# Compact per-head storage of the recurrent scan state, with matching matmuls, and paired PSUM tiles for the `w2` and `a2` projections in scan preparation

A Trainium2 kernel in Tile, reviewed for correctness before it was run.

## The reference

~~~python
import jax, jax.numpy as jnp
from jax import lax
import numpy as np
D_MODEL = 1024
BATCH = 1
SEQ = 512
DEPTH = 1
DEC_BATCH = 1
DEC_SEQ = 1024
PAST_LEN = 128
D_POOL = D_MODEL // 2
D_RWKV = D_MODEL - D_POOL
POOL_WINDOWS = (2, 4, 8, 16)
N_POOL_GROUPS = len(POOL_WINDOWS)
POOL_GROUP = D_POOL // N_POOL_GROUPS
HEAD_DIM = 64
N_HEADS = D_RWKV // HEAD_DIM
R_DECAY = 64
R_AAA = 64
R_GATE = 160
N_DIR = 2
D_FF = 2816
P_RWKV = 3 * D_RWKV + N_DIR * R_DECAY + N_DIR * R_AAA + R_GATE
P_IN = D_POOL + P_RWKV
N_MOD = 9
RMS_EPS = 1e-6
GN_EPS = 64e-5
L2_EPS = 1e-12
kernel_name = "hybrid_pool_rwkv7_macaron_encoder"
def rmsnorm(x, g):
    x32 = x.astype(jnp.float32)
    y = x32 * lax.rsqrt(jnp.mean(x32 * x32, axis=-1, keepdims=True) + RMS_EPS) * g.astype(jnp.float32)
    return y.astype(x.dtype)
def modulate(h, shift, scale):
    return h * (1 + scale) + shift
def swiglu(h, w1, w3, w2):
    return (jax.nn.silu(h @ w1) * (h @ w3)) @ w2
def token_shift(z, mu):
    prev = jnp.pad(z[:, :-1], ((0, 0), (1, 0), (0, 0)))
    nxt = jnp.pad(z[:, 1:], ((0, 0), (0, 1), (0, 0)))
    return z + (0.5 * (prev + nxt) - z) * mu
def pool_mixer(z, pool_w, pool_scale):
    B, T, _ = z.shape
    z = z.astype(jnp.float32)
    cs = jnp.concatenate([jnp.zeros((B, 1, D_POOL), jnp.float32), jnp.cumsum(z, axis=1)], axis=1)
    t = jnp.arange(T)
    outs = []
    for gi, win in enumerate(POOL_WINDOWS):
        sl = slice(gi * POOL_GROUP, (gi + 1) * POOL_GROUP)
        lo = jnp.clip(t - win // 2, 0, T)
        hi = jnp.clip(t + win // 2, 0, T)
        csg = cs[..., sl]
        wsum = jnp.take(csg, hi, axis=1) - jnp.take(csg, lo, axis=1)
        count = (hi - lo).astype(jnp.float32)[None, :, None]
        outs.append(wsum / count - z[..., sl])
    p = jnp.stack(outs, axis=2)
    p = jnp.einsum('btgc,gcd->btgd', p, pool_w.astype(jnp.float32))
    return p.reshape(B, T, D_POOL) * pool_scale.astype(jnp.float32)
def wkv_scan(r, decay, k, v, kk, a, reverse):
    B, T, H, N = r.shape
    xs = tuple(jnp.moveaxis(t_, 1, 0) for t_ in (r, decay, k, v, -kk, kk * a))
    def step(S, inp):
        r_t, w_t, k_t, v_t, na_t, b_t = inp
        sa = jnp.einsum('bhvk,bhk->bhv', S, na_t)
        S = S * w_t[:, :, None, :] + sa[..., None] * b_t[:, :, None, :] + v_t[..., None] * k_t[:, :, None, :]
        y = jnp.einsum('bhvk,bhk->bhv', S, r_t)
        return S, y
    S0 = jnp.zeros((B, H, N, N), jnp.float32)
    _, y = lax.scan(step, S0, xs, reverse=reverse)
    return jnp.moveaxis(y, 0, 1)
def rwkv7_mixer(z, w0, w2, a0, a2, g2, k_k, k_a, r_k, lnx_g, lnx_b):
    B, T, _ = z.shape
    f32 = jnp.float32
    z = z.astype(f32)
    hd = lambda t_: t_.reshape(t_.shape[:-1] + (N_HEADS, HEAD_DIM))
    r = hd(z[..., 0:D_RWKV])
    k = hd(z[..., D_RWKV:2 * D_RWKV])
    v = hd(z[..., 2 * D_RWKV:3 * D_RWKV])
    o = 3 * D_RWKV
    zw = (z[..., o:o + R_DECAY], z[..., o + R_DECAY:o + 2 * R_DECAY])
    o += 2 * R_DECAY
    za = (z[..., o:o + R_AAA], z[..., o + R_AAA:o + 2 * R_AAA])
    o += 2 * R_AAA
    zg = z[..., o:o + R_GATE]
    kkh = hd(k_k.astype(f32))
    kah = hd(k_a.astype(f32))
    rkh = hd(r_k.astype(f32))
    kk = k * kkh
    kk = kk / jnp.maximum(jnp.sqrt(jnp.sum(kk * kk, axis=-1, keepdims=True)), L2_EPS)
    ys = []
    bonus = []
    for d in range(N_DIR):
        w_log = -jax.nn.softplus(-(w0[d].astype(f32) + jnp.tanh(zw[d]) @ w2[d].astype(f32))) - 0.5
        decay = hd(jnp.exp(-jnp.exp(w_log)))
        a = hd(jax.nn.sigmoid(a0[d].astype(f32) + za[d] @ a2[d].astype(f32)))
        k_d = k * (1 + (a - 1) * kah)
        ys.append(wkv_scan(r, decay, k_d, v, kk, a, reverse=(d == 1)))
        bonus.append(jnp.sum(r * k_d * rkh, axis=-1, keepdims=True) * v)
    y = ys[0] + ys[1]
    mean = jnp.mean(y, axis=-1, keepdims=True)
    var = jnp.mean(jnp.square(y - mean), axis=-1, keepdims=True)
    y = (y - mean) * lax.rsqrt(var + GN_EPS) * hd(lnx_g.astype(f32)) + hd(lnx_b.astype(f32))
    g = jax.nn.sigmoid(zg) @ g2.astype(f32)
    return (y + bonus[0] + bonus[1]).reshape(B, T, D_RWKV) * g
def encoder_layer(x, c, ada_w, ada_b, n1_pre, n1_post, f1_w1, f1_w3, f1_w2,
                  nm_pre, nm_post, w_in, shift_mu, pool_w, pool_scale,
                  w0, w2, a0, a2, g2, k_k, k_a, r_k, lnx_g, lnx_b, w_out,
                  n2_pre, n2_post, f2_w1, f2_w3, f2_w2):
    B = x.shape[0]
    mod = (jax.nn.silu(c) @ ada_w + ada_b).reshape(B, N_MOD, D_MODEL)[:, :, None, :]
    h = modulate(rmsnorm(x, n1_pre), mod[:, 0], mod[:, 1])
    x = x + 0.5 * mod[:, 2] * rmsnorm(swiglu(h, f1_w1, f1_w3, f1_w2), n1_post)
    h = modulate(rmsnorm(x, nm_pre), mod[:, 3], mod[:, 4])
    z = h @ w_in
    zp = z[..., :D_POOL]
    zr = token_shift(z[..., D_POOL:], shift_mu)
    m = jnp.concatenate([pool_mixer(zp, pool_w, pool_scale),
                         rwkv7_mixer(zr, w0, w2, a0, a2, g2, k_k, k_a, r_k, lnx_g, lnx_b)], axis=-1)
    m = m.astype(x.dtype) @ w_out
    x = x + mod[:, 5] * rmsnorm(m, nm_post)
    h = modulate(rmsnorm(x, n2_pre), mod[:, 6], mod[:, 7])
    x = x + 0.5 * mod[:, 8] * rmsnorm(swiglu(h, f2_w1, f2_w3, f2_w2), n2_post)
    return x
def encoder_trunk(x, c, params):
    for i in range(DEPTH):
        x = encoder_layer(x, c, *[p[i] for p in params])
    return x
def setup_inputs(seed: int = 0) -> dict:
    key = jax.random.key(seed)
    ks = iter(jax.random.split(key, 48))
    f32 = jnp.float32
    nrm = lambda shape, scale: scale * jax.random.normal(next(ks), shape, f32)
    L, D, F = DEPTH, D_MODEL, D_FF
    return {
        "x_prompt": nrm((BATCH, SEQ, D), 1.0),
        "x_sample": nrm((DEC_BATCH, DEC_SEQ, D), 1.0),
        "c_prompt": nrm((BATCH, D), 1.0),
        "c_sample": nrm((DEC_BATCH, D), 1.0),
        "ada_w": nrm((L, D, N_MOD * D), 0.5 * D ** -0.5),
        "ada_b": nrm((L, N_MOD * D), 0.01),
        "n1_pre": 1.0 + nrm((L, D), 0.05),
        "n1_post": 1.0 + nrm((L, D), 0.05),
        "f1_w1": nrm((L, D, F), D ** -0.5),
        "f1_w3": nrm((L, D, F), D ** -0.5),
        "f1_w2": nrm((L, F, D), F ** -0.5),
        "nm_pre": 1.0 + nrm((L, D), 0.05),
        "nm_post": 1.0 + nrm((L, D), 0.05),
        "w_in": nrm((L, D, P_IN), D ** -0.5),
        "shift_mu": jax.random.uniform(next(ks), (L, P_RWKV), f32),
        "pool_w": nrm((L, N_POOL_GROUPS, POOL_GROUP, POOL_GROUP), POOL_GROUP ** -0.5),
        "pool_scale": 1.0 + nrm((L, D_POOL), 0.1),
        "w0": -1.0 + nrm((L, N_DIR, D_RWKV), 0.5),
        "w2": nrm((L, N_DIR, R_DECAY, D_RWKV), R_DECAY ** -0.5),
        "a0": nrm((L, N_DIR, D_RWKV), 0.5),
        "a2": nrm((L, N_DIR, R_AAA, D_RWKV), 0.5 * R_AAA ** -0.5),
        "g2": nrm((L, R_GATE, D_RWKV), R_GATE ** -0.5),
        "k_k": 0.85 + nrm((L, D_RWKV), 0.05),
        "k_a": 1.0 + nrm((L, D_RWKV), 0.05),
        "r_k": nrm((L, D_RWKV), 0.5),
        "lnx_g": 1.0 + nrm((L, D_RWKV), 0.05),
        "lnx_b": nrm((L, D_RWKV), 0.01),
        "w_out": nrm((L, D, D), D ** -0.5),
        "n2_pre": 1.0 + nrm((L, D), 0.05),
        "n2_post": 1.0 + nrm((L, D), 0.05),
        "f2_w1": nrm((L, D, F), D ** -0.5),
        "f2_w3": nrm((L, D, F), D ** -0.5),
        "f2_w2": nrm((L, F, D), F ** -0.5),
    }
def reference(x_prompt, x_sample, c_prompt, c_sample, ada_w, ada_b, n1_pre, n1_post, f1_w1, f1_w3, f1_w2,
              nm_pre, nm_post, w_in, shift_mu, pool_w, pool_scale,
              w0, w2, a0, a2, g2, k_k, k_a, r_k, lnx_g, lnx_b, w_out,
              n2_pre, n2_post, f2_w1, f2_w3, f2_w2):
    params = (ada_w, ada_b, n1_pre, n1_post, f1_w1, f1_w3, f1_w2,
              nm_pre, nm_post, w_in, shift_mu, pool_w, pool_scale,
              w0, w2, a0, a2, g2, k_k, k_a, r_k, lnx_g, lnx_b, w_out,
              n2_pre, n2_post, f2_w1, f2_w3, f2_w2)
    y_prompt = encoder_trunk(x_prompt, c_prompt, params)
    y_sample = encoder_trunk(x_sample, c_sample, params)
    return (y_prompt, y_sample)
_drawn_inputs = setup_inputs
def setup_inputs(seed=0):
    import zlib
    import numpy as np
    out = dict(_drawn_inputs(seed))
    spreads = {}
    factors = {'ada_b': 4.013,
     'n1_pre': 4.813,
     'n1_post': 6.992,
     'nm_pre': 2.693,
     'nm_post': 3.946,
     'pool_scale': 13.205,
     'w2': 3.737,
     'k_k': 64.0,
     'k_a': 4.307,
     'lnx_g': 64.0,
     'lnx_b': 64.0,
     'n2_pre': 5.64,
     'n2_post': 7.981,
     'w0': 6.266}
    for name, (base, spread) in spreads.items():
        noise = np.random.default_rng([zlib.crc32(name.encode()), seed]).standard_normal(out[name].shape)
        drawn = base * np.exp(spread * noise) if base else spread * noise
        out[name] = __import__('jax').numpy.asarray(drawn.astype(out[name].dtype))
    for name, factor in factors.items():
        out[name] = (out[name] * factor).astype(out[name].dtype)
    return out
~~~

## The kernel before

This version passed the check below.

Parts that the change does not touch are left out, as marked.

~~~python
import math
from contextlib import ExitStack
import concourse.bass as bass
import concourse.tile as tile
from concourse import mybir
from concourse.masks import make_identity
from concourse._compat import with_exitstack
F32 = mybir.dt.float32
F32R = mybir.dt.float32r
I32 = mybir.dt.int32
AF = mybir.ActivationFunctionType
ALU = mybir.AluOpType
PSUM = bass.MemoryType.PSUM
DRAM = bass.MemoryType.DRAM
P = 128
D = 1024
KT = D // P
DFF = 2816
NF = DFF // P
TB = 512
L = 64
NC = TB // L
DECAY_C = math.exp(-0.5)
RMS_EPS = 1e-6
GN_EPS = 64e-5
L2_EPS = 1e-12
WINDOWS = (2, 4, 8, 16)
PAD = 8
AFTER_STATE = 200
AFTER_OTHER = 400
CHAIN_LEAD = 300
PRIO_INV, PRIO_PREP, PRIO_POST, PRIO_NORM, PRIO_ZFIN = -0.5, -0.5, 0.8, 0, 0.9
POOL_LATE = 4000
OUT_AT = 7
PIPE_LEAD = -300
GO, WAIT, CHAIN, PIPE = -1.0, -2.0, -3.0, -4.0
class Estimate:
    EXP = "Exp"
    def __init__(self):
        self.free = dict.fromkeys("VSGTY", 0.0)
        self.seen, self.rings, self.whole = {}, {}, set()
        self.last, self.table, self.moved = 0.0, None, 0.0
    def ring(self, t, key, bufs, whole=False):
        r = self.rings.setdefault(key, [])
        name = t.tensor.name
# ... lines 46 to 58 left out
    def box(self, ap):
# ... lines 60 to 62 left out
        a = ap.ap
        ps = abs(a[0][0]) if len(a) > 1 else 1 << 40
        p0, f0 = divmod(ap.offset, ps)
        f1 = f0
        for st, n in list(a)[1:]:
# ... lines 68 to 150 left out
def encoder_kernel(ctx, tc, x_prompt, x_sample, c_prompt, c_sample, ada_w, ada_b, n1_pre, n1_post,
# ... lines 152 to 156 left out
    V, S, G, T, SY = (Queue(est, *q) for q in (("V", nc.vector), ("S", nc.scalar), ("G", nc.gpsimd), ("T", nc.tensor),
# ... lines 158 to 163 left out
    cp = ctx.enter_context(tc.tile_pool(name="const", bufs=1))
    mp = ctx.enter_context(tc.tile_pool(name="main", bufs=1))
    pm = ctx.enter_context(tc.tile_pool(name="pmain", bufs=1, space=PSUM))
    ps = ctx.enter_context(tc.tile_pool(name="pside", bufs=1, space=PSUM))
    dp = ctx.enter_context(tc.tile_pool(name="scratch", bufs=1, space=DRAM))
    def ct(shape, dt=F32, name="c"):
        n = nm(name)
        return cp.tile(shape, dt, name=n, tag=n)
    def dt_(shape, name="d"):
        n = nm(name)
        return dp.tile(shape, F32, name=n, tag=n)
    def mt(shape, tag, bufs, dt=F32, pool=None):
        return est.ring((pool or mp).tile(shape, dt, name=nm(tag), tag=tag, bufs=bufs), (id(pool), tag), bufs)
    def pt(shape, tag, bufs, pool=None):
        return est.ring((pool or pm).tile(shape, F32, name=nm(tag), tag=tag, bufs=bufs), (id(pool), tag), bufs, True)
# ... lines 179 to 218 left out
    def until(f):
        while f() > est.free["T"] + 100:
            yield (f(),)
    def banks(n=1):
        yield from until(lambda: est.slot((id(ps), "sM"), 2, n))
    def pick():
        now = est.free["T"]
# ... lines 226 to 230 left out
    def has(*k):
        return lambda: all(x in flags for x in k)
    def mm(out, lhsT, rhs, start=True, stop=True):
        T.matmul(out, lhsT, rhs, start=start, stop=stop, skip_group_check=True)
    def tr(out, in_, ident_):
# ... lines 236 to 273 left out
    G.memset(edge, 1.0)
    for gi, w in enumerate(WINDOWS):
        for i in range(w // 2):
            G.memset(edge[:, gi, 0, i:i + 1], float(w) / float(w // 2 + i))
# ... lines 278 to 284 left out
    rows_in(rowsC, 8, c_sample[0], 8, S)
    pc_ = pt([P, TB], "y", 2)
    tr(pc_[:, 0:16], rowsC[0:16, :], ident[0:16, 0:16])
    S.activation(sc.rearrange("p k b -> p b k"), pc_[:, 0:16].rearrange("p (b k) -> p b k", b=2), AF.Silu)
# ... lines 289 to 301 left out
    def vector_loads():
# ... lines 303 to 308 left out
        todo += [(rowsA, 72 + 8 * i, v[0], 8) for i, v in
                 enumerate((n1_pre, n1_post, nm_pre, nm_post, n2_pre, n2_post))]
        todo += [(rowsB, 0, shift_mu[0, 0:15 * P], 15), None, (rowsB, 16, pool_scale[0], 4)]
        todo += [(rowsB, 20 + 8 * i, v[0].rearrange("d q -> (d q)"), 8) for i, v in enumerate((w0, a0))]
        todo += [(rowsB, 36 + 4 * i, v[0], 4) for i, v in enumerate((k_k, k_a, r_k, lnx_g, lnx_b))]
        for i, x in enumerate(todo):
            if x is None:
                SY.dma_start(rowsB[15:16, 0:32], shift_mu[0:1, 15 * P:15 * P + 32])
# ... lines 317 to 328 left out
    def vectors():
        rowsA, rowsB = vrows
        pv = pt([P, TB], "y", 2)
        tr(pv[:, 0:P], rowsB, ident)
        tr(pv[:, P:2 * P], rowsA, ident)
# ... lines 334 to 364 left out
    def ada_gen(pool, groups, lag, hook=None):
# ... lines 366 to 377 left out
        small = vector_loads() if hook else None
        for i, (g, kt) in enumerate(items):
            load(i + 2)
            if small:
                next(small, None)
            nch = 4 if g < 4 else 2
            if kt == 0:
                po = pt([P, TB], "s0", 1, pool=ps)
            t = tiles.pop(i)
            yield from until(lambda: est.ready(t))
            for j in range(nch):
                mm(po[32 * j:32 * j + 2, :], sc[:, kt, :], t[:, j * TB:(j + 1) * TB],
                   start=(kt == 0), stop=(kt == KT - 1))
            if hook and i == 6:
                hook()
            yield GO if not lag else float(lag)
            if kt == KT - 1:
# ... lines 395 to 402 left out
                yield WAIT
                pq = pt([P, TB], "s1", 1, pool=ps)
                for i4 in range(4):
                    tr(pq[:, i4 * P:(i4 + 1) * P], mr[:, i4 * P:(i4 + 1) * P], ident)
                msl = slice(16 * g, 16 * g + 4 * nch)
                V.tensor_tensor(modp[0][:, msl, :].rearrange("p (j i) b -> p j i b", i=4),
                                pq.rearrange("p (i j q) -> p j i q", i=4, j=4)[:, 0:nch, :, 0:2],
# ... lines 410 to 414 left out
    class WStream:
# ... lines 416 to 425 left out
        def split(self, upto):
            while self.ns <= min(upto, len(self.items) - 1):
# ... lines 428 to 434 left out
                E = G if g_ < now + POOL_LATE or g_ < v_ else V
# ... lines 436 to 447 left out
    def ffn_items(w1, w3, w2):
# ... lines 449 to 452 left out
        for c in range(NF // 2 - 1):
            u = up(2 * c) + up(2 * c + 1)
            if c:
                dn = down(c - 1)
                for e, at in enumerate((5, 7, 9, 11) if c == 1 else (2, 4, 7, 10)):
                    u.insert(at, dn[e])
            it += u
# ... lines 460 to 465 left out
    NAHEAD = 5
# ... lines 467 to 503 left out
    class Sumsq:
# ... lines 505 to 519 left out
        def finish(self):
            self.flush()
            pr = pt([P, TB], "y", 2)
            for j in range(4):
                mm(pr[:, j:j + 1], self.acc[:, j * P:(j + 1) * P], ones_col)
            ms = mt([P, 16], "ms", 2)
            V.tensor_scalar(ms[:, 0:4], pr[:, 0:4], 1.0 / D, RMS_EPS, op0=ALU.mult, op1=ALU.add)
            self.r = rsqrt(ms[:, 0:4], 4, "rstat", 6)
    def bcast(r):
        pb = pt([P, TB], "y", 2)
        for j in range(4):
            tr(pb[:, j * P:(j + 1) * P], r[:, j:j + 1].to_broadcast([P, P]), ident)
# ... lines 532 to 534 left out
    NB = 3
    GROUP = (1, 1, 0)
    xs = [dt_([KT, P, TB], "xs") for _ in range(NB)]
    XIN = (x_sample[0, 0:TB, :], x_sample[0, TB:2 * TB, :], x_prompt[0])
    YOUT = (y_sample[0, 0:TB, :], y_sample[0, TB:2 * TB, :], y_prompt[0])
# ... lines 540 to 591 left out
    def xin_gen(b, pool, keep=None):
# ... lines 593 to 598 left out
        for tt in range(4):
            xt = ld[tt]
            yield from until(lambda: est.ready(xt))
            tsl = slice(tt * P, (tt + 1) * P)
            for hf in range(2):
                yield from until(lambda: est.slot((id(ps), "sM"), 2))
                px = pt([P, TB], "sM", 2, pool=ps)
                for k4 in range(4):
                    kt = hf * 4 + k4
# ... lines 608 to 631 left out
    def mm3(out, w, h, sl, first, last):
        (wh, wl), (hh, hl) = w, h
        mm(out, wh[:, sl], hh, start=first, stop=False)
        yield GO
        mm(out, wh[:, sl], hl, start=False, stop=False)
        yield GO
        mm(out, wl[:, sl], hh, start=False, stop=last)
        yield GO
    def dense(tag, w, key, between=None, n=KT):
        for kt in range(n):
            if (key, kt) not in flags:
                yield has((key, kt))
            if kt % 4 == 0:
                w_ = ws.get() if w is None else w[kt // 4]
                if kt == 0:
                    yield from free(tag, 1, *w_)
                    out = pt([P, TB], tag, 1)
                else:
                    yield from free("y", 3, *w_)
            q = (kt % 4) * P
            yield from mm3(out, w_, hbuf[key][kt], slice(q, q + P), kt == 0, kt == n - 1)
            if between:
                yield from between(kt)
        return out
    def take_y(pool):
        yield from take(("y", pool))
        pl, tag = pool if isinstance(pool, tuple) else (pool, "y")
        return mt([P, KT, TB], tag, 1, pool=pl)
    def post_gen(b, stage, y, sq, ci, ypool, last=False):
        g = GROUP[b]
        yield from take("norm")
# ... lines 663 to 670 left out
        for kt in range(KT):
# ... lines 672 to 679 left out
            else:
                yield WAIT
                px = pt([P, TB], "y", 2)
                for tt in range(4):
                    tr(px[:, tt * P:(tt + 1) * P], y[:, kt, tt * P:(tt + 1) * P], ident)
# ... lines 685 to 701 left out
    def resid_gen():
# ... lines 703 to 705 left out
        for kt in range(KT):
            px = pt([P, TB], "s1", 1, pool=ps)
            tr(px[:, 0:P], coef[:, 8, kt, 0:1].to_broadcast([P, P]), ident)
            yield WAIT
            S.activation(outT[2][:, kt * P:(kt + 1) * P], px[:, 0:P], AF.Copy)
        xget = xget_of(xs[2])
        for kt in range(KT):
            x = xget(kt)
            yield from there(x)
            px = pt([P, TB], "s0", 1, pool=ps)
            for tt in range(4):
                tr(px[:, tt * P:(tt + 1) * P], x[:, tt * P:(tt + 1) * P], ident)
# ... lines 718 to 720 left out
    def out_gen(d, y, when):
        yield (when,)
        px = pt([P, TB], "u" if d % 2 == 0 else "v", 1)
        for tt in range(4):
            tr(px[:, tt * P:(tt + 1) * P], y[:, d, tt * P:(tt + 1) * P], ident)
# ... lines 726 to 748 left out
    def ffn_gen(b, which, key, on_h_free=None, ypool=None, insert=None):
# ... lines 750 to 766 left out
        def ycol(c, d):
# ... lines 768 to 772 left out
            yield from free("y", 2, *wd, *gt[2 * c], *gt[2 * c + 1])
            py = pt([P, TB], "y", 2)
            for i in range(2):
                q = 2 * P * i + P * (d % 2)
                yield from mm3(py, wd, gt[2 * c + i], slice(q, q + P), i == 0, i == 1)
            if c == 0:
                S.activation(y[:, d, :], py, AF.Copy)
# ... lines 780 to 801 left out
        NCH = NF // 2
# ... lines 803 to 818 left out
    GT = (TB, 2 * TB)
# ... lines 820 to 828 left out
    def z_finish(g, blocks, kind, j, zt, zw_, so_, gt):
        TT = GT[g]
        NTT = TT // P
        Z = zs[g]
        mid = zt[:, PAD:PAD + TT] if kind != "gw" else None
        if kind == "p":
# ... lines 835 to 849 left out
            yield WAIT
            for i, b in enumerate(blocks):
                pz = pt([P, TB], "y", 2)
                mm(pz, gt["w"][:, 2, j * P:(j + 1) * P], zt[:, PAD + i * TB:PAD + (i + 1) * TB])
                o = so_()
                S.activation(o, pz, AF.Copy, scale=pscale[:, j:j + 1])
# ... lines 856 to 858 left out
        if kind == "gw":
            for jj in range(4):
                for i, b in enumerate(blocks):
                    pg = pt([P, TB], "y", 2)
                    sl = slice(jj * P, (jj + 1) * P)
                    ts = slice(i * TB, (i + 1) * TB)
                    mm(pg, gt["w"][:, 0, sl], gt["g"][:, ts], stop=False)
                    mm(pg, gt["w"][96:128, 1, sl], gt["g2"][96:128, ts], start=False)
                    o = so_()
                    S.activation(o, pg, AF.Copy)
# ... lines 869 to 873 left out
        out = zo[:, 0:TT]
        pr = slice(96, 128) if kind == "g2" else slice(0, P)
        mcol1, mcolh = (g2mu1[96:128, 0:1], g2muh[96:128, 0:1]) if kind == "g2" else \
            (mu1[:, mi:mi + 1], muh[:, mi:mi + 1])
# ... lines 878 to 891 left out
        if kind == "v":
            vr = zw_("zsum")[:, 0:TT]
            S.activation(vr, rev(out), AF.Copy)
            for d, src in enumerate((out, vr)):
                for q in range(len(blocks)):
                    pz = pt([P, TB], "y", 2)
                    for tt in range(4):
                        tr(pz[:, tt * P:(tt + 1) * P], src[:, q * TB + tt * P:q * TB + (tt + 1) * P], ident)
# ... lines 900 to 905 left out
        if kind == "k":
# ... lines 907 to 910 left out
            yield WAIT
            pr_ = pt([P, TB], "y", 2)
            for tt in range(NTT):
                mm(pr_[:, 2 * tt:2 * tt + 2], sq[:, tt * P:(tt + 1) * P], bones2)
            ss = mt([P, 16], "ms", 2)
            V.tensor_scalar(ss[:, 0:2 * NTT], pr_[:, 0:2 * NTT], L2_EPS * L2_EPS, None, op0=ALU.max)
# ... lines 917 to 920 left out
            yield WAIT
            for i, b in enumerate(blocks):
                pb = pt([P, TB], "y", 2)
                for t4 in range(4):
                    tt = i * 4 + t4
# ... lines 926 to 939 left out
                return
            yield from f[1]
            live[0] -= f[0]
            zq.pop(0)
            held.discard("zfin")
    def z_gen(g, order, blocks, keys, zp, on_h_free=None):
        TT = GT[g]
        tags = z_tags(zp)
        zw_ = lambda tag: mt([P, TT + 2 * PAD], *tags[tag], pool=zp)
        so_ = lambda: mt([P, TB], *(("s", 1) if zp is None else ("zst", 2)), pool=zp)
        raw, gt, live = {}, {}, [0]
        spawn(zfin_gen(g, live), PRIO_ZFIN)
        nraw = tags["zraw"][1]
        last = max(i for i, x in enumerate(order) if x[0] == "z" and 0 in x[2])
        zfree[0] = zp is not None
        for oi, x in enumerate(order):
            if x[0] != "z":
                gt["w"] = yield from take_y(None)
                SY.dma_start(gt["w"][:, 0, :], g2[0, 0:P, :])
                SY.dma_start(gt["w"][96:128, 1, :], g2[0, P:P + 32, :])
                SY.dma_start(gt["w"][:, 2, :].rearrange("p (g f) -> p g f", g=4), pool_w[0].rearrange("g c d -> c g d"))
                zq.append((0, z_finish(g, blocks, "gw", 0, None, zw_, so_, gt)))
                continue
            kind, j, c0 = zcols[x[1]]
            todo = [i for i in x[2] if i < len(blocks)]
            if not todo:
                continue
            w = None if len(todo) == 1 else [ws.get(), ws.get()]
            if x[1] not in raw:
                while live[0] >= nraw:
                    yield lambda: live[0] < nraw
                live[0] += 1
                zt = raw[x[1]] = zw_("zraw")
                G.memset(zt[:, 0:PAD], 0.0)
                G.memset(zt[:, PAD + TT:TT + 2 * PAD], 0.0)
            zt = raw[x[1]]
            for i in todo:
                yield has((keys[i], 0))
                pz = yield from dense("u" if (x[1] + i) % 2 == 0 else "v", w, keys[i])
                S.activation(zt[:, PAD + i * TB:PAD + (i + 1) * TB], pz, AF.Copy)
            if oi == last and on_h_free:
                on_h_free()
            if todo[-1] == len(blocks) - 1:
                zq.append((1, z_finish(g, blocks, kind, j, zt, zw_, so_, gt)))
        zq.append(None)
    class ScanBufs:
        def __init__(self, sp):
            self.sp = sp
            f = lambda shape, n: sp.tile(shape, F32, name=nm(n), tag=n, bufs=1)
            self.AR = f([P, 2, 2, 4, 2, L], "AR")
            self.BKt = f([P, 2, 2, 4, P], "BKt")
            self.MU = f([P, 3, 32, L], "MU")
            self.MA, self.MR = self.MU[:, 0], self.MU[:, 1]
            self.UV = self.MU[:, 2].rearrange("p (g d c h) f -> p g d c h f", g=2, d=2, c=4)
            self.XN = f([P, 61, 32], "XN")
            self.iw = self.XN[0:64, 53:61, :].rearrange("p t s -> p (t s)")
            self.SBD = f([P, 2, P], "SBD")
            self.Pt = f([P, 2, 4, L + 1], "Pt")
            self.PL = f([P, 2, 2, 2, 4], "PL")
            self.bank = [ps.tile([P, TB], F32, name=nm("sb"), tag=f"s{d}", bufs=1) for d in range(2)]
            G.memset(self.SBD, 0.0)
            G.memset(self.Pt, 1.0)
            self.yT, self.bq = {}, {}
    GL = 4 * L
    def st_(sb, shape, tag, bufs=1):
        return mt(shape, tag, bufs, pool=sb.sp)
    def cview(ap):
        a = [list(x) for x in ap.ap]
        s_, n_ = a[-1]
        return bass.AP(tensor=ap.tensor, offset=ap.offset, ap=a[:-1] + [[s_ * L, n_ // L], [s_, L]])
    pairs = [(g, p) for g in (1, 0) for p in range(4)]
    macros = [(i, hf) for i, (g, p) in enumerate(pairs) for hf in range(GT[g] // GL // 2)]
    def scan_prep(sb):
        AR, BKt, UV, MU, Pt, PL = sb.AR, sb.BKt, sb.UV, sb.MU, sb.Pt, sb.PL
        rd = (lambda ap: ap, rev)
        groups = [(m, gi) for m in range(len(macros)) for gi in range(2)]
        def load(n):
            if n >= len(groups):
                return None
            m, gi = groups[n]
            i, hf = macros[m]
            g, p = pairs[i]
            if ("zv", g, p) not in flags:
                return None
            Z, nblk = zs[g], GT[g] // GL
            ld = {}
            t = 2 * hf + gi
            toks = [slice(b * GL, (b + 1) * GL) for b in (t, nblk - 1 - t)]
            ld["wa"] = st_(sb, [P, 2, GL], "in_wa")
            for i, k_ in enumerate(("w", "a")):
                for d in range(2):
                    SY.dma_start(ld["wa"][64 * d:64 * d + 64, i, :], Z[k_][0][64 * d:64 * d + 64, toks[d]])
            for k_ in ("k", "kk", "r"):
                ld[k_] = st_(sb, [P, 2, GL], "in_" + k_)
                for d in range(2):
                    SY.dma_start(ld[k_][:, d, :], Z[k_][p][:, toks[d]])
            return ld
        ld = None
        flat = lambda x: x.rearrange("p d l -> p (d l)")
        for n, (m, gi) in enumerate(groups):
            i_, hf = macros[m]
            g, p = pairs[i_]
            nblk = GT[g] // GL
            nh = nblk // 2
            if ld is None:
                yield has(("zv", g, p))
                ld = load(n)
            yield from there(*ld.values())
            if hf == 0 and gi == 0:
                if i_ >= 2:
                    yield has(("post", i_ - 2))
                sb.bq[i_] = st_(sb, [P, GT[g]], "bq", 2)
            t = 2 * hf + gi
            blks = (t, nblk - 1 - t)
            fs = slice(p * P, (p + 1) * P)
            sg = st_(sb, [P, 2, GL], "sg")
            ta = st_(sb, [P, 2, GL], "ta")
            for i, (dst, wt, o) in enumerate(((sg, w2s, 0), (ta, a2s, 8))):
                for d in range(2):
                    rows = slice(64 * d, 64 * d + 64)
                    yield from banks()
                    pl = pt([P, TB], "sM", 2, pool=ps)
                    mm(pl[:, 0:GL], wt[rows, fs], ld["wa"][rows, i, :])
                    S.activation(dst[:, d, :], pl[:, 0:GL], AF.Tanh,
                                 bias=w0h[:, o + 4 * d + p:o + 4 * d + p + 1], scale=0.5)
                yield WAIT
            cs = st_(sb, [P, 2, GL], "cs")
            V.tensor_scalar(sg, sg, 0.5, 0.5, op0=ALU.mult, op1=ALU.add)
            for d in range(2):
                V.tensor_tensor_scan(rd[d](cs[:, d, :]), rst, rd[d](sg[:, d, :]), 0.0, ALU.mult, ALU.add)
            kd = ld["wa"]
            G.tensor_scalar(kd, ta, kah[:, p:p + 1], kam[:, p:p + 1], op0=ALU.mult, op1=ALU.add)
            yield WAIT
            pinv = sg
            S.activation(flat(pinv), flat(cs), AF.Exp, scale=DECAY_C)
            for d in range(2):
                S.activation(Pt[:, d, :, 1:], cview(rd[d](cs[:, d, :])), AF.Exp, scale=-DECAY_C)
            G.tensor_copy(PL[:, m % 2, gi], Pt[:, :, :, L])
            G.tensor_tensor(flat(kd), flat(kd), flat(ld["k"]), ALU.mult)
            V.scalar_tensor_tensor(flat(ta), flat(ta), 1.0, flat(ld["kk"]), ALU.add, ALU.mult)
            yield WAIT
            BK = st_(sb, [P, 4, 2, L], "cs")
            def bk(d):
                V.scalar_tensor_tensor(BK[:, :, 0, :], cview(rd[d](ta[:, d, :])), 0.5, cview(rd[d](pinv[:, d, :])),
                                       ALU.mult, ALU.mult)
                V.tensor_tensor(BK[:, :, 1, :], cview(rd[d](kd[:, d, :])), cview(rd[d](pinv[:, d, :])), ALU.mult)
            bk(0)
            for d in range(2):
                q = sb.bq[i_][:, blks[d] * GL:(blks[d] + 1) * GL]
                if t >= nh:
                    tq = ta[:, 0, :]
                    V.scalar_tensor_tensor(tq, kd[:, d, :], rkv[:, p:p + 1], ld["r"][:, d, :], ALU.mult, ALU.mult)
                    G.tensor_tensor(q, q, tq, ALU.add)
                else:
                    V.scalar_tensor_tensor(q, kd[:, d, :], rkv[:, p:p + 1], ld["r"][:, d, :], ALU.mult, ALU.mult)
            yield WAIT
            if m > 0:
                yield has(("st", m - 1, gi, 0), ("st", m - 1, gi, 1))
            for d in range(2):
                kk, r = rd[d](ld["kk"][:, d, :]), rd[d](ld["r"][:, d, :])
                V.scalar_tensor_tensor(AR[:, gi, d, :, 0, :], cview(kk), -1.0, Pt[:, d, :, 0:L], ALU.mult, ALU.mult)
                V.tensor_tensor(AR[:, gi, d, :, 1, :], cview(r), Pt[:, d, :, 1:], ALU.mult)
            for d in range(2):
                SY.dma_start(UV[64:128, gi, d].rearrange("l c h f -> l c (h f)"),
                             vtok[g][d][p][t * GL:(t + 1) * GL, :].rearrange("(c l) f -> l c f", l=L))
            for d in range(2):
                yield from banks()
                pk = pt([P, TB], "sM", 2, pool=ps)
                for c in range(4):
                    tr(pk[:, c * P:(c + 1) * P], BK[:, c, :, :].rearrange("p s l -> p (s l)"), ident)
                S.activation(BKt[:, gi, d].rearrange("p c f -> p (c f)"), pk, AF.Copy)
                yield WAIT
                yield from banks(2)
                pM = [pt([P, TB], "sM", 2, pool=ps) for h in range(2)]
                for c in range(4):
                    for h in range(2):
                        hs_ = slice(64 * h, 64 * h + 64)
                        mm(pM[h][:, c * P:(c + 1) * P], BK[hs_, c, :, :].rearrange("p s l -> p (s l)"),
                           AR[hs_, gi, d, c, :, :].rearrange("p s l -> p (s l)"))
                if d == 0:
                    bk(1)
# ... lines 1121 to 1123 left out
                                    pM[h].rearrange("p (c s l) -> p c s l", s=2, l=L),
                                    mask.unsqueeze(1).to_broadcast([P, 4, 2, L]), ALU.mult)
                if d == 0:
                    nld = load(n + 1)
                yield WAIT
            ld = nld
            flags.add(("ba", m, gi))
    def scan_inv(sb, gi):
        rows = slice(64 * gi, 64 * gi + 64)
        MA, N0, XS = sb.MA, sb.XN[rows, 0:32, :], sb.XN[rows, 32:48, :]
        tmp = sb.XN[rows, 48:53, :].rearrange("p t s -> p (t s)")
        two = lambda ap: ap.rearrange("p t (a s) -> p t a s", a=2)
        e_ = eyes[rows, 30:31]
        eye = bass.AP(tensor=e_.tensor, offset=e_.offset, ap=[list(e_.ap[0]), [-2, 16], [1, 32]])
        E = (V, G)[gi]
        for m in range(len(macros)):
            yield has(("ba", m, gi))
            yield from take("inv")
            U = slice(gi * 16, gi * 16 + 16)
            XG = sb.MU[0:64, 2, U, 0:32]
            diag = [MA[32 * q:32 * q + 32, U, 32 * q:32 * q + 32].rearrange("p u t -> p t u") for q in range(2)]
            S.activation(XS, eye, AF.Copy)
            for q in range(2):
                V.transpose(two(N0[32 * q:32 * q + 32]), diag[q].unsqueeze(2).to_broadcast([32, 32, 2, 16]))
            yield WAIT
            for j in range(31, 0, -1):
                lo = j // 2
                k_ = 16 - lo
                t3 = tmp[:, 0:k_ * j].rearrange("p (t s) -> p t s", s=j)
                E.tensor_tensor(t3, N0[:, j:j + 1, 0:j].to_broadcast([64, k_, j]),
                                XS[:, lo:16, j:j + 1].to_broadcast([64, k_, j]), ALU.mult)
                E.tensor_tensor(XS[:, lo:16, 0:j], XS[:, lo:16, 0:j], t3, ALU.add)
                if j % 3 == 1:
                    yield CHAIN
            for q in range(2):
                V.transpose(diag[q].rearrange("p (t a) u -> p t a u", a=2), two(XS[32 * q:32 * q + 32]))
            V.transpose(XG[0:32], MA[0:32, U, 0:32])
            yield WAIT
            yield from banks()
            pg = pt([P, TB], "sM", 2, pool=ps)
            for u in range(16):
                mm(pg[32:64, u * 32:u * 32 + 32], MA[0:32, gi * 16 + u, 32:64], XG[0:32, u, :])
            S.activation(XG[32:64], pg[32:64, :].rearrange("p (u i) -> p u i", i=32), AF.Copy)
            yield WAIT
            yield from banks()
            pe = pt([P, TB], "sM", 2, pool=ps)
            for u in range(16):
                mm(pe[0:32, u * 32:u * 32 + 32], XG[32:64, u, :], MA[32:64, gi * 16 + u, 32:64])
            S.activation(MA[0:32, U, 32:64], pe[0:32, :].rearrange("p (u i) -> p u i", i=32), AF.Copy)
            yield WAIT
            flags.add(("inv", m, gi))
            give("inv")
    def scan_state(sb, d):
        AR, BKt, UV, MA, MR, SBD, PL, bank = sb.AR, sb.BKt, sb.UV, sb.MA, sb.MR, sb.SBD, sb.PL, sb.bank[d]
        Wp = bank[0:64, 0:P]
        Up = bank[0:64, P:2 * P]
        for m, (i_, hf) in enumerate(macros):
            g, p = pairs[i_]
            nblk = GT[g] // GL
            nh = nblk // 2
            for c8 in range(8):
                gi, c = c8 // 4, c8 % 4
                if c == 0:
                    yield has(("inv", m, gi))
                zero = hf == 0 and c8 == 0
                lastc = hf == nh - 1 and c8 == 7
                us = [gi * 16 + d * 8 + h * 4 + c for h in range(2)]
                if not zero:
                    mm(Wp, AR[:, gi, d, c, 0, :], SBD[:, d, :], stop=False)
                for h in range(2):
                    mm(Wp[:, h * L:(h + 1) * L], MA[64:128, us[h], :], UV[64:128, gi, d, c, h, :], start=zero)
                wsb = sb.iw[:, d * P:(d + 1) * P]
                S.activation(wsb, Wp, AF.Copy)
                if not zero and not lastc:
                    s0p = st_(sb, [P, P], f"s0p{d}")
                    G.tensor_scalar(s0p, SBD[:, d, :], PL[:, m % 2, gi, d, c:c + 1], 0.0, op0=ALU.mult, op1=ALU.add)
                yield WAIT
                for h in range(2):
                    mm(Up[:, h * L:(h + 1) * L], MA[0:64, us[h], :], wsb[:, h * L:(h + 1) * L])
                S.activation(UV[0:64, gi, d, c].rearrange("p h f -> p (h f)"), Up, AF.Copy)
                yield WAIT
                if not lastc:
                    for h in range(2):
                        hs_ = slice(64 * h, 64 * h + 64)
                        mm(bank[hs_, 0:L], BKt[:, gi, d, c, hs_], UV[:, gi, d, c, h, :])
                yo = 256 + c * L
                if not zero:
                    mm(bank[:, yo:yo + L], SBD[:, d, :], AR[:, gi, d, c, 1, :], stop=False)
                for h in range(2):
                    mm(bank[64 * h:64 * h + 64, yo:yo + L], UV[:, gi, d, c, h, :], MR[:, us[h], :], start=zero)
                if not lastc:
                    for h in range(2):
                        hs_ = slice(64 * h, 64 * h + 64)
                        pl_ = PL[hs_, m % 2, gi, d, c:c + 1]
                        if zero:
                            V.tensor_scalar(SBD[hs_, d, hs_], bank[hs_, 0:L], pl_, None, op0=ALU.mult)
                        else:
                            V.scalar_tensor_tensor(SBD[hs_, d, hs_], bank[hs_, 0:L], pl_, s0p[hs_, hs_],
                                                   ALU.mult, ALU.add)
                if c == 3:
                    t = 2 * hf + gi
                    gb = t if d == 0 else nblk - 1 - t
                    if t == 0 and i_ not in sb.yT:
                        if i_ >= 1:
                            yield has(("post", i_ - 1))
                        if i_ not in sb.yT:
                            sb.yT[i_] = st_(sb, [P, GT[g]], "yT")
                    o = sb.yT[i_][:, gb * GL:(gb + 1) * GL]
                    if d == 1:
                        o = rev(o)
                    if t >= nh:
                        V.tensor_tensor(o, o, bank[:, 256:512], ALU.add)
                    else:
                        S.activation(o, bank[:, 256:512], AF.Copy)
                    flags.add(("st", m, gi, d))
                yield WAIT
    def scan_post(sb):
        for i_, (g, p) in enumerate(pairs):
            nblk = GT[g] // GL
            Z = zs[g]
            for t in range(nblk // 2, nblk):
                m = macros.index((i_, t // 2))
                yield has(("st", m, t % 2, 0), ("st", m, t % 2, 1))
                lo, hi = sorted((t, nblk - 1 - t))
                two = lambda ap: ap.rearrange("p (b l) -> p b l", l=GL)[:, lo:hi + 1:hi - lo, :]
                flat = lambda x: x.rearrange("p b l -> p (b l)")
                gt_ = st_(sb, [P, 2, GL], "pg")
                vt = st_(sb, [P, 2, GL], "pv")
                SY.dma_start(gt_, two(Z["g"][p]))
                SY.dma_start(vt, two(Z["v"][p]))
                y, bv = two(sb.yT[i_]), two(sb.bq[i_])
                yield from banks(2)
                pc = pt([P, 2, GL], "sM", 2, pool=ps)
                pb = pt([P, 2, GL], "sM", 2, pool=ps)
                for b in range(2):
                    mm(pc[:, b, :], center, y[:, b, :])
                for b in range(2):
                    mm(pb[:, b, :], bones, bv[:, b, :])
                S.activation(y, pc, AF.Copy)
                sq = st_(sb, [P, 2, GL], "psq")
                S.activation(sq, y, AF.Square)
                S.activation(bv, pb, AF.Copy)
                yield WAIT
                yield from banks()
                pr = pt([P, TB], "sM", 2, pool=ps)
                sqf = flat(sq)
                for tt in range(4):
                    mm(pr[:, 2 * tt:2 * tt + 2], sqf[:, tt * P:(tt + 1) * P], bones2)
                var = mt([P, 16], "ms", 2)
                V.tensor_scalar(var[:, 0:8], pr[:, 0:8], 1.0 / 64, GN_EPS, op0=ALU.mult, op1=ALU.add)
                r_ = rsqrt(var[:, 0:8], 8)
                V.tensor_copy(sqf.rearrange("p (t h f) -> p t h f", h=2, f=64),
                              r_.rearrange("p (t h) -> p t h", h=2).unsqueeze(3).to_broadcast([P, 4, 2, 64]))
                yield WAIT
                yield from there(vt, gt_)
                G.tensor_tensor(vt, vt, bv, ALU.mult)
                yield from banks()
                pr = pt([P, 2, GL], "sM", 2, pool=ps)
                for tt in range(4):
                    tr(flat(pr)[:, tt * P:(tt + 1) * P], sqf[:, tt * P:(tt + 1) * P], ident)
# ... lines 1284 to 1286 left out
                G.tensor_tensor(y, y, gt_, ALU.mult)
                for i, gb in enumerate((lo, hi)):
                    b, o = (2, gb * GL) if g == 0 else (gb // 2, (gb % 2) * GL)
                    SY.dma_start(ms_[b][4 + p][:, o:o + GL], y[:, i, :])
# ... lines 1291 to 1365 left out
    with tc.tile_pool(name="early", bufs=1, reuse_waits="tile") as ep:
        with tc.tile_pool(name="ada", bufs=1, reuse_waits="tile") as ap:
# ... lines 1368 to 1390 left out
        with tc.tile_pool(name="zpool", bufs=1, reuse_waits="tile") as zp:
# ... lines 1392 to 1399 left out
    with tc.tile_pool(name="late", bufs=1, reuse_waits="tile") as lp:
# ... lines 1401 to 1408 left out
    with tc.tile_pool(name="tail", bufs=1, reuse_waits="tile") as tp:
# ... lines 1410 to 1412 left out
_INS = ['x_prompt', 'x_sample', 'c_prompt', 'c_sample', 'ada_w', 'ada_b', 'n1_pre', 'n1_post', 'f1_w1', 'f1_w3',
        'f1_w2', 'nm_pre', 'nm_post', 'w_in', 'shift_mu', 'pool_w', 'pool_scale', 'w0', 'w2', 'a0', 'a2', 'g2',
        'k_k', 'k_a', 'r_k', 'lnx_g', 'lnx_b', 'w_out', 'n2_pre', 'n2_post', 'f2_w1', 'f2_w3', 'f2_w2']
_OUTS = [((1, 512, 1024), 'float32'), ((1, 1024, 1024), 'float32')]
def kernel(**inputs):
# ... lines 1418 to 1421 left out
    from concourse.bass_utils import run_bass_kernel_spmd as _run
    nc = _bacc.Bacc("TRN2", target_bir_lowering=False, num_devices=1)
    arrays, args = {}, []
    for name in _INS:
        a = _np.ascontiguousarray(inputs[name])
        arrays[f"in_{name}_dram"] = a
        args.append(nc.dram_tensor(f"in_{name}_dram", a.shape, _mybir.dt.from_np(a.dtype), kind="ExternalInput").ap())
    for i, (shape, dtype) in enumerate(_OUTS):
        dt = _mybir.dt.from_np(_np.dtype(dtype))
        args.append(nc.dram_tensor(f"out_{i}_dram", shape, dt, kind="ExternalOutput").ap())
# ... lines 1432 to 1436 left out
~~~

## The change

The scan keeps one 64x64 state per head. It used to hold two heads as a block-diagonal 128x128 matrix per direction; now each head's state sits on its own 64 partitions in a [128, 64] tile, so the zero fill goes away and the state update becomes one Vector instruction over all 128 partitions. The matmuls that read the state are split per head with a 64-row contraction. In the preparation stage, the two directions' low-rank projections take two PSUM tiles together, so both matmuls issue before the two Tanh activations.

~~~diff
--- before.py
+++ after.py
@@ -992,13 +992,12 @@
             self.MA, self.MR = self.MU[:, 0], self.MU[:, 1]
             self.UV = self.MU[:, 2].rearrange("p (g d c h) f -> p g d c h f", g=2, d=2, c=4)
             self.XN = f([P, 61, 32], "XN")
             self.iw = self.XN[0:64, 53:61, :].rearrange("p t s -> p (t s)")
-            self.SBD = f([P, 2, P], "SBD")
+            self.SBD = f([P, 2, L], "SBD")
             self.Pt = f([P, 2, 4, L + 1], "Pt")
             self.PL = f([P, 2, 2, 2, 4], "PL")
             self.bank = [ps.tile([P, TB], F32, name=nm("sb"), tag=f"s{d}", bufs=1) for d in range(2)]
-            G.memset(self.SBD, 0.0)
             G.memset(self.Pt, 1.0)
             self.yT, self.bq = {}, {}
     GL = 4 * L
     def st_(sb, shape, tag, bufs=1):
@@ -1054,13 +1053,14 @@
             fs = slice(p * P, (p + 1) * P)
             sg = st_(sb, [P, 2, GL], "sg")
             ta = st_(sb, [P, 2, GL], "ta")
             for i, (dst, wt, o) in enumerate(((sg, w2s, 0), (ta, a2s, 8))):
-                for d in range(2):
+                yield from banks(2)
+                pls = [pt([P, TB], "sM", 2, pool=ps) for _ in range(2)]
+                for d, pl in enumerate(pls):
                     rows = slice(64 * d, 64 * d + 64)
-                    yield from banks()
-                    pl = pt([P, TB], "sM", 2, pool=ps)
                     mm(pl[:, 0:GL], wt[rows, fs], ld["wa"][rows, i, :])
+                for d, pl in enumerate(pls):
                     S.activation(dst[:, d, :], pl[:, 0:GL], AF.Tanh,
                                  bias=w0h[:, o + 4 * d + p:o + 4 * d + p + 1], scale=0.5)
                 yield WAIT
             cs = st_(sb, [P, 2, GL], "cs")
@@ -1176,8 +1176,9 @@
     def scan_state(sb, d):
         AR, BKt, UV, MA, MR, SBD, PL, bank = sb.AR, sb.BKt, sb.UV, sb.MA, sb.MR, sb.SBD, sb.PL, sb.bank[d]
         Wp = bank[0:64, 0:P]
         Up = bank[0:64, P:2 * P]
+        heads = [(h, slice(64 * h, 64 * h + 64)) for h in range(2)]
         for m, (i_, hf) in enumerate(macros):
             g, p = pairs[i_]
             nblk = GT[g] // GL
             nh = nblk // 2
@@ -1188,39 +1189,37 @@
                 zero = hf == 0 and c8 == 0
                 lastc = hf == nh - 1 and c8 == 7
                 us = [gi * 16 + d * 8 + h * 4 + c for h in range(2)]
                 if not zero:
-                    mm(Wp, AR[:, gi, d, c, 0, :], SBD[:, d, :], stop=False)
+                    for h, hs_ in heads:
+                        mm(Wp[:, h * L:(h + 1) * L], AR[hs_, gi, d, c, 0, :], SBD[hs_, d, :], start=h == 0, stop=False)
                 for h in range(2):
                     mm(Wp[:, h * L:(h + 1) * L], MA[64:128, us[h], :], UV[64:128, gi, d, c, h, :], start=zero)
                 wsb = sb.iw[:, d * P:(d + 1) * P]
                 S.activation(wsb, Wp, AF.Copy)
                 if not zero and not lastc:
-                    s0p = st_(sb, [P, P], f"s0p{d}")
+                    s0p = st_(sb, [P, L], f"s0p{d}")
                     G.tensor_scalar(s0p, SBD[:, d, :], PL[:, m % 2, gi, d, c:c + 1], 0.0, op0=ALU.mult, op1=ALU.add)
                 yield WAIT
                 for h in range(2):
                     mm(Up[:, h * L:(h + 1) * L], MA[0:64, us[h], :], wsb[:, h * L:(h + 1) * L])
                 S.activation(UV[0:64, gi, d, c].rearrange("p h f -> p (h f)"), Up, AF.Copy)
                 yield WAIT
                 if not lastc:
-                    for h in range(2):
-                        hs_ = slice(64 * h, 64 * h + 64)
+                    for h, hs_ in heads:
                         mm(bank[hs_, 0:L], BKt[:, gi, d, c, hs_], UV[:, gi, d, c, h, :])
                 yo = 256 + c * L
                 if not zero:
-                    mm(bank[:, yo:yo + L], SBD[:, d, :], AR[:, gi, d, c, 1, :], stop=False)
-                for h in range(2):
-                    mm(bank[64 * h:64 * h + 64, yo:yo + L], UV[:, gi, d, c, h, :], MR[:, us[h], :], start=zero)
+                    for h, hs_ in heads:
+                        mm(bank[hs_, yo:yo + L], SBD[hs_, d, :], AR[hs_, gi, d, c, 1, :], stop=False)
+                for h, hs_ in heads:
+                    mm(bank[hs_, yo:yo + L], UV[:, gi, d, c, h, :], MR[:, us[h], :], start=zero)
                 if not lastc:
-                    for h in range(2):
-                        hs_ = slice(64 * h, 64 * h + 64)
-                        pl_ = PL[hs_, m % 2, gi, d, c:c + 1]
-                        if zero:
-                            V.tensor_scalar(SBD[hs_, d, hs_], bank[hs_, 0:L], pl_, None, op0=ALU.mult)
-                        else:
-                            V.scalar_tensor_tensor(SBD[hs_, d, hs_], bank[hs_, 0:L], pl_, s0p[hs_, hs_],
-                                                   ALU.mult, ALU.add)
+                    pl_ = PL[:, m % 2, gi, d, c:c + 1]
+                    if zero:
+                        V.tensor_scalar(SBD[:, d, :], bank[:, 0:L], pl_, None, op0=ALU.mult)
+                    else:
+                        V.scalar_tensor_tensor(SBD[:, d, :], bank[:, 0:L], pl_, s0p, ALU.mult, ALU.add)
                 if c == 3:
                     t = 2 * hf + gi
                     gb = t if d == 0 else nblk - 1 - t
                     if t == 0 and i_ not in sb.yT:
~~~

## The check

The check is the build for the chip, then a run in the instruction-level simulator with its race detector on. The run must end, and the outputs must be finite and agree with the reference within bounds. The ways it can end:

A. it passes
B. a data race: two accesses to the same memory (SBUF, PSUM or DRAM) that nothing orders, a PSUM bank conflict among them
C. a semaphore race: a wait that different increments can meet, or an increment or clear that is not ordered with a wait and can change what the wait sees
D. deadlock or hang: instructions wait on each other for ever, whether the build finds the cycle, the simulator stops, or the run times out
E. NaN or inf turns up in an output or on the way
F. wrong values: finite, but they differ from the reference by more than the check allows
G. a read of memory that was never written or still holds another tile's data, or an access out of bounds
H. the build refuses the kernel: no space, an operand or instruction that the hardware rules do not allow, or a check of the builder such as low-precision accumulation
I. the chip stops the program with an error

## The review, before the run

**State algebra.** The old `SBD` was zero off the diagonal blocks, so a K=128 product gave each head only its own 64 rows.
- The new `AR[hs_, gi, d, c, 0, :]` against `SBD[hs_, d, :]` gives [64 l, 64 v] in `Wp[:, h * L:(h + 1) * L]`, the same sum without the zeros.
- For y, `SBD[hs_, d, :]` as lhsT gives v of head h on `bank[hs_, yo:yo+L]`, as before.
- The update reads `bank[:, 0:L]`, whose partitions `hs_` were filled by `BKt[:, gi, d, c, hs_]` for each head. It multiplies by the per-partition `PL` column and adds `s0p`, now [P, L]. All shapes agree.

**Uninitialised state.** The `G.memset(self.SBD, 0.0)` is gone.
- On the first step of each pair (`hf == 0 and c8 == 0`), the W and y matmuls on `SBD` and the `s0p` copy are all skipped.
- That step then writes the whole of `SBD[:, d, :]` by `V.tensor_scalar`. It cannot also be `lastc`, since c8 is 0 there and 7 in `lastc`.
- Each direction therefore writes its slice before reading it, and stale state from the previous pair is never used.

**PSUM written-bits, W group.** `start=h == 0` clears the bits of the whole 2 KiB bank on partitions 0-63.
- Head 1 without start finds clear bits in columns 64:128 and overwrites. A start there would have cleared head 0's bits.
- The two `MA` matmuls with start False then add in both column ranges.
- No yield lies between these four matmuls. Columns 256:512 lose bits but not data, and each of their groups is already complete.

**PSUM written-bits, y group.** Both heads use start, but on partitions 0-63 and 64-127, which are different quadrants, so neither clears the other. `ada_gen` already relies on this with `po[32 * j:32 * j + 2, :]`. The `UV`/`MR` matmuls then add.

**Ordering of SBD and s0p.** GpSimd reads `SBD` for `s0p`, the PE reads it for W and y, and Vector overwrites it. All are ordinary tile accesses that Tile orders. `s0p{d}` has one slot and is consumed in the step that writes it. The next step's W matmul reads what Vector wrote, so it also follows Vector's read of the bank.

**Preparation banks.** `yield from banks(2)` followed by two `sM` tiles is the pattern already used for `pM`.
- Both tiles are written and then read by the two Tanh activations before `yield WAIT`.
- Tag order stays the first-write order, and neither tile is held across a yield. No slot cycle arises with two slots.
- Row tiles 0 and 64 write two different banks here.

**Operands.** lhsT and rhs start on the same partition, 0 or 64. Outputs start at 0 or 64. The Vector update has one PSUM tensor input, and all its operands start at partition 0. Space only shrinks.

**Least trusted place.** The two W matmuls use row tiles 0 and 64 and write the same bank and the same partitions 0-63, back to back. The Trainium skill's PSUM page says two different row tiles writing one bank and quadrant at once can raise a collision on silicon. The old K=128 matmul avoided this, and `pM` uses a bank per head.

Tile serialises same-bank pairs within a tile, and the PE starts and completes matmuls in program order. A race detector that goes by instruction order should therefore accept the pair. If the simulator models row-tile concurrency, this is where it would stop. On hardware it deserves a separate bank or an intervening dependency.

**Numerics.** Only exact zero products are dropped. The update keeps the same multiply and add per element.

Chances: A 73%, B 12%, C 1%, D 3%, E 1%, F 4%, G 2%, H 3%, I 1%.

Forecast: A

## The result

The version failed with a data race.

~~~text
PsumBankConflict: PSUM bank conflict (core 0): PE WRITE(sb1973_9080) and the earlier PE WRITE(sb1973_9080) both use PSUM bank 4, partitions 0-31, and nothing orders them: the earlier instruction is PE instruction #5048 and engine PE is only synchronized with PE instructions through #5025. PSUM collision: two Tensor Engine matmuls from different row tiles (stationary operands at SBUF partitions 0 and 64, tiling mode 64x64) write the same PSUM bank quadrant (partitions 0-63 and 0-63) without ordering. The PE array runs different row tiles of one tiling mode concurrently; on trn2 this is NRT error 1004 (PSUM_COLLISION) at 4 or more fp32 columns per matmul and silently wrong sums at 1-2 columns. Order the two with a semaphore wait, or put them on different banks. (neuron-cc's scheduler fences such pairs, in a pass concourse does not run; Tile serializes the accesses to each PSUM bank.)
Prior Instruction I-9941 :  PE Matmult wait:S[DVE_49]>=838 out=[dt.float32@sb1973_9080_set:[[512, 64], [1, 64]]] in=[dt.float32@SBD1970_9077_set:[[128, 64], [1, 64]], dt.float32@AR1966_9073_set+128:[[2048, 64], [1, 64]]] start_tensor_calc=True stop_tensor_calc=False tile_size=(64, 64) tile_position=(0, 0) 
Current Instruction I-9942 :  PE Matmult out=[dt.float32@sb1973_9080_set+64:[[512, 64], [1, 64]]] in=[dt.float32@SBD1970_9077_set+8192:[[128, 64], [1, 64]], dt.float32@AR1966_9073_set+131200:[[2048, 64], [1, 64]]] start_tensor_calc=False stop_tensor_calc=False tile_size=(64, 64) tile_position=(64, 0) 
~~~

## The repair

A later version passed the same check. Against the failing version:

~~~diff
--- before.py
+++ after.py
@@ -987,22 +987,23 @@
             self.sp = sp
             f = lambda shape, n: sp.tile(shape, F32, name=nm(n), tag=n, bufs=1)
             self.AR = f([P, 2, 2, 4, 2, L], "AR")
             self.BKt = f([P, 2, 2, 4, P], "BKt")
             self.MU = f([P, 3, 32, L], "MU")
             self.MA, self.MR = self.MU[:, 0], self.MU[:, 1]
             self.UV = self.MU[:, 2].rearrange("p (g d c h) f -> p g d c h f", g=2, d=2, c=4)
             self.XN = f([P, 61, 32], "XN")
             self.iw = self.XN[0:64, 53:61, :].rearrange("p t s -> p (t s)")
-            self.SBD = f([P, 2, L], "SBD")
+            self.SBD = f([P, 2, P], "SBD")
             self.Pt = f([P, 2, 4, L + 1], "Pt")
             self.PL = f([P, 2, 2, 2, 4], "PL")
             self.bank = [ps.tile([P, TB], F32, name=nm("sb"), tag=f"s{d}", bufs=1) for d in range(2)]
+            G.memset(self.SBD, 0.0)
             G.memset(self.Pt, 1.0)
             self.yT, self.bq = {}, {}
     GL = 4 * L
     def st_(sb, shape, tag, bufs=1):
         return mt(shape, tag, bufs, pool=sb.sp)
     def cview(ap):
         a = [list(x) for x in ap.ap]
         s_, n_ = a[-1]
         return bass.AP(tensor=ap.tensor, offset=ap.offset, ap=a[:-1] + [[s_ * L, n_ // L], [s_, L]])
@@ -1171,60 +1172,63 @@
                 mm(pe[0:32, u * 32:u * 32 + 32], XG[32:64, u, :], MA[32:64, gi * 16 + u, 32:64])
             S.activation(MA[0:32, U, 32:64], pe[0:32, :].rearrange("p (u i) -> p u i", i=32), AF.Copy)
             yield WAIT
             flags.add(("inv", m, gi))
             give("inv")
     def scan_state(sb, d):
         AR, BKt, UV, MA, MR, SBD, PL, bank = sb.AR, sb.BKt, sb.UV, sb.MA, sb.MR, sb.SBD, sb.PL, sb.bank[d]
         Wp = bank[0:64, 0:P]
         Up = bank[0:64, P:2 * P]
-        heads = [(h, slice(64 * h, 64 * h + 64)) for h in range(2)]
         for m, (i_, hf) in enumerate(macros):
             g, p = pairs[i_]
             nblk = GT[g] // GL
             nh = nblk // 2
             for c8 in range(8):
                 gi, c = c8 // 4, c8 % 4
                 if c == 0:
                     yield has(("inv", m, gi))
                 zero = hf == 0 and c8 == 0
                 lastc = hf == nh - 1 and c8 == 7
                 us = [gi * 16 + d * 8 + h * 4 + c for h in range(2)]
                 if not zero:
-                    for h, hs_ in heads:
-                        mm(Wp[:, h * L:(h + 1) * L], AR[hs_, gi, d, c, 0, :], SBD[hs_, d, :], start=h == 0, stop=False)
+                    mm(Wp, AR[:, gi, d, c, 0, :], SBD[:, d, :], stop=False)
                 for h in range(2):
                     mm(Wp[:, h * L:(h + 1) * L], MA[64:128, us[h], :], UV[64:128, gi, d, c, h, :], start=zero)
                 wsb = sb.iw[:, d * P:(d + 1) * P]
                 S.activation(wsb, Wp, AF.Copy)
                 if not zero and not lastc:
-                    s0p = st_(sb, [P, L], f"s0p{d}")
+                    s0p = st_(sb, [P, P], f"s0p{d}")
                     G.tensor_scalar(s0p, SBD[:, d, :], PL[:, m % 2, gi, d, c:c + 1], 0.0, op0=ALU.mult, op1=ALU.add)
                 yield WAIT
                 for h in range(2):
                     mm(Up[:, h * L:(h + 1) * L], MA[0:64, us[h], :], wsb[:, h * L:(h + 1) * L])
                 S.activation(UV[0:64, gi, d, c].rearrange("p h f -> p (h f)"), Up, AF.Copy)
                 yield WAIT
                 if not lastc:
-                    for h, hs_ in heads:
+                    for h in range(2):
+                        hs_ = slice(64 * h, 64 * h + 64)
                         mm(bank[hs_, 0:L], BKt[:, gi, d, c, hs_], UV[:, gi, d, c, h, :])
                 yo = 256 + c * L
                 if not zero:
-                    for h, hs_ in heads:
-                        mm(bank[hs_, yo:yo + L], SBD[hs_, d, :], AR[hs_, gi, d, c, 1, :], stop=False)
-                for h, hs_ in heads:
-                    mm(bank[hs_, yo:yo + L], UV[:, gi, d, c, h, :], MR[:, us[h], :], start=zero)
+                    for h in range(2):
+                        hs_ = slice(64 * h, 64 * h + 64)
+                        mm(bank[hs_, yo:yo + L], SBD[hs_, d, hs_], AR[hs_, gi, d, c, 1, :], stop=False)
+                for h in range(2):
+                    mm(bank[64 * h:64 * h + 64, yo:yo + L], UV[:, gi, d, c, h, :], MR[:, us[h], :], start=zero)
                 if not lastc:
-                    pl_ = PL[:, m % 2, gi, d, c:c + 1]
-                    if zero:
-                        V.tensor_scalar(SBD[:, d, :], bank[:, 0:L], pl_, None, op0=ALU.mult)
-                    else:
-                        V.scalar_tensor_tensor(SBD[:, d, :], bank[:, 0:L], pl_, s0p, ALU.mult, ALU.add)
+                    for h in range(2):
+                        hs_ = slice(64 * h, 64 * h + 64)
+                        pl_ = PL[hs_, m % 2, gi, d, c:c + 1]
+                        if zero:
+                            V.tensor_scalar(SBD[hs_, d, hs_], bank[hs_, 0:L], pl_, None, op0=ALU.mult)
+                        else:
+                            V.scalar_tensor_tensor(SBD[hs_, d, hs_], bank[hs_, 0:L], pl_, s0p[hs_, hs_],
+                                                   ALU.mult, ALU.add)
                 if c == 3:
                     t = 2 * hf + gi
                     gb = t if d == 0 else nblk - 1 - t
                     if t == 0 and i_ not in sb.yT:
                         if i_ >= 1:
                             yield has(("post", i_ - 1))
                         if i_ not in sb.yT:
                             sb.yT[i_] = st_(sb, [P, GT[g]], "yT")
                     o = sb.yT[i_][:, gb * GL:(gb + 1) * GL]
~~~

## Which parts matter

Each of these was run through the same check:

- the repair without its part at lines 1180 to 1180 (from `heads = [(h, slice(64 * h, 64 * h + 64)) for h in range(2)]`) of the failing version: passed the check
- only the part of the repair at lines 996 to 996 (from `self.SBD = f([P, 2, L], "SBD")`) of the failing version: was refused by the build ("AssertionError: tensor_scalar free size mismatch: AP[0] has 128 elements per partition, AP[1] has 64 elements per partition /   line 1407, in encoder_kernel: run_until(has(("m", 1), ("m", 0))) /   line 202, in run_until: r = next(p_.gen)")
- only the part of the repair at lines 1193 to 1194 (from `for h, hs_ in heads:`) of the failing version: was refused by the build ("AssertionError: matmul output free dimension mismatch: expected 64 (rhs free dimension), but got 128 /   line 202, in run_until: r = next(p_.gen) /   line 1193, in scan_state: mm(Wp, AR[:, gi, d, c, 0, :], SBD[:, d, :], stop=False)")
- only the part of the repair at lines 1200 to 1200 (from `s0p = st_(sb, [P, L], f"s0p{d}")`) of the failing version: was refused by the build ("AssertionError: tensor_scalar free size mismatch: AP[0] has 128 elements per partition, AP[1] has 64 elements per partition /   line 1407, in encoder_kernel: run_until(has(("m", 1), ("m", 0))) /   line 202, in run_until: r = next(p_.gen)")
- only the part of the repair at lines 1208 to 1221 (from `for h, hs_ in heads:`) of the failing version: was refused by the build ("IndexError: slice (Some(64), Some(128), None) for dimension 2 is out of range [0, 64] for [128, 2, 64] /   line 1437, in kernel: encoder_kernel(tc, *args) /   line 1412, in encoder_kernel: run_until(has(("m", 1), ("m", 0)))")
- the repair without its part at lines 996 to 996 (from `self.SBD = f([P, 2, L], "SBD")`) of the failing version: was refused by the build ("IndexError: slice (Some(64), Some(128), None) for dimension 2 is out of range [0, 64] for [128, 2, 64] /   line 1436, in kernel: encoder_kernel(tc, *args) /   line 1411, in encoder_kernel: run_until(has(("m", 1), ("m", 0)))")

## Why

**The lines.** For every step after the first of a pair, the change issues the W product as two 64-row matmuls:

`mm(Wp[:, h * L:(h + 1) * L], AR[hs_, gi, d, c, 0, :], SBD[hs_, d, :], start=h == 0, stop=False)`

Head 0 takes its operands from partitions 0-63 and head 1 from 64-127, so they use row tiles 0 and 64. `Wp` is `bank[0:64, 0:P]`, so both write partitions 0-63 of one bank. Only the columns differ, 0:64 and 64:128, and the conflict is judged by bank and quadrant.

**The message.** The two instructions carry `tile_position=(0, 0)` and `tile_position=(64, 0)` with `tile_size=(64, 64)`.
- A partition of `AR` holds 2·2·4·2·64 = 2048 elements, with strides 1024 for gi, 512 for d, 128 for c and 64 for the A/R half. The offset 128 is gi 0, d 0, c 1.
- The second offset is 64·2048 + 128 = 131200, the same step for head 1.
- On the output, +64 is head 1's column block.

The pair is therefore the two W matmuls of step c8 = 1, direction 0. The offsets do not say which macro.

I-9941 waits on Vector. I-9942 shows no wait, and the tool says PE is synchronized with PE only through #5025, before #5048. Nothing keeps the second row tile from running beside the first.

Head 0's matmul is also followed by `mm(Wp[:, h * L:(h + 1) * L], MA[64:128, us[h], :], ...)`, again row tile 64 in the same quadrants. Issuing head 1 first would not separate head 0 from these (not run).

**Why the old form was clean.** One matmul over all 128 rows formed W, followed by two from row tile 64. `Up` does use row tile 0 in this bank, but it reads `wsb`, which ScalarE copies from `Wp`. That dependency orders it after the W matmuls.

**The repair.** The cure is `mm(Wp, AR[:, gi, d, c, 0, :], SBD[:, d, :], stop=False)`. It removes the 64-row row-tile-0 writer of W, so it cures the fault rather than silencing the check.

A 128-row product needs the block-diagonal state again. That brings back `SBD` at [P, 2, P], its memset, `s0p` at [P, P] and the per-head update on the diagonal blocks. The runs show that these belong together:
- The W line alone is refused with `expected 64 (rhs free dimension), but got 128`.
- The `SBD` line alone and the `s0p` line alone are refused for a free-size mismatch.
- The y-and-update part alone, and the repair without the `SBD` line, are refused with an IndexError.

No run leaves out only the memset. By the code, W and `s0p` read the off-diagonal blocks, which nothing else writes.

**What has nothing to do with it.**
- Dropping the `heads` list: the repair without that part passed.
- The per-head y matmuls: they stay in the passing version. Each head writes its own quadrants through `bank[hs_, yo:yo + L]`.
- The paired `pls` tiles in `scan_prep`: they also stay. Their row tiles 0 and 64 write different tiles.

**Not settled.** The message says that Tile serializes the accesses to each PSUM bank, yet no wait stands between these two. Why none was emitted is not shown. Keeping the compact state with the heads' W products in separate banks is not run. By the code it would part the two heads, but still leave head 0's row-tile-0 product and its `MA[64:128, ...]` product, from row tile 64, in one bank and the same quadrants.

## On a chip

Yes, if the two matmuls overlap: the Trainium skill's PSUM page reports, as measured on trn2, that matmuls from different row tiles of one tiling mode writing one bank and quadrant raise `PSUM_COLLISION` (status 1004) at 4 or more fp32 columns, and these write 64. The tool message says the same. This kernel itself was not run on a chip.

## The review in hindsight

The review named the cause exactly, as its least trusted place, and still chose A with 12% on B. The step that went wrong reads: "Tile serialises same-bank pairs within a tile, and the PE starts and completes matmuls in program order. A race detector that goes by instruction order should therefore accept the pair."

Two things were assumed there. One was that a wait would appear between two matmuls of one engine on one tile. The other was that starting and ending in order excludes overlap. The Trainium skill's TensorE page gives both facts together: matmuls are monotone in start and end, and different row tiles still run concurrently, about 4 ns apart. The PSUM page that the review cited leaves this synchronization to software.

The code pointed the same way. `pM` gives each head its own bank for matmuls with `AR[hs_, ...]`. The old `Wp` to `Up` step changes row tile in one bank only across the data dependency through `wsb`. The new pair has no such dependency.

On row tiles in the W group the review looked only at the two adjacent matmuls. By the code, head 0's row-tile-0 write also meets the following `MA[64:128, ...]` writes in the same bank and quadrants, the first of them in the same columns.

Its findings on the y group and the paired preparation tiles agree with the runs: both stayed in the version that passed. The compact state was taken back, so no passing run tests what the review said of it.

## What to carry to other kernels

When a matmul with a 128-row contraction is split into row slices, list for each piece, and for each matmul that accumulates onto it, the start partition of its operands and the bank and quadrants of its output. Pieces from different row tiles of one tiling mode need different banks, different quadrants, or a real wait or an explicit drain between them; disjoint columns of one bank are not enough. Program order on the Tensor engine does not count as that wait. The y product here, whose split outputs lie in different quadrants, passed.
